# A change to a kernel

A Trainium2 kernel in raw Bass. Each change is traced through the code before it is run; then its result is given, and at the end why.

## The inputs

From the reference program:

~~~python
D_MODEL = 1024
BATCH = 1
SEQ = 256
DEPTH = 2
N_MIXERS = 2
N_HGRN_LAYERS = (DEPTH + 1) // 2
N_DSA_LAYERS = DEPTH // 2
HGRN_EXPAND = 128
HGRN_HEADS = D_MODEL // HGRN_EXPAND
HGRN_DK = HGRN_EXPAND
HGRN_DV = D_MODEL // HGRN_HEADS
HGRN_CHUNK = 32
ATT_HEADS = 16
ATT_HEAD_DIM = D_MODEL // ATT_HEADS
ATT_KV_HEADS = 2
ATT_GROUP = ATT_HEADS // ATT_KV_HEADS
IDX_HEADS = 8
IDX_HEAD_DIM = 64
TOPK_MAX = 256
Q_BLOCK = 128
DSA_SPLITS = (ATT_HEADS * ATT_HEAD_DIM, ATT_KV_HEADS * ATT_HEAD_DIM, ATT_KV_HEADS * ATT_HEAD_DIM,
              IDX_HEADS * IDX_HEAD_DIM, IDX_HEAD_DIM, IDX_HEADS)
DSA_IN_WIDTH = sum(DSA_SPLITS)
REL_BUCKETS = 32
REL_MAX_DIST = 128
D_FF = 2816
CONV_WIDTH = 3
EPS = 1e-6
NEG_BIG = -1e30
TINY = 1e-30
N_EVEN = (DEPTH + 1) // 2
N_ODD = DEPTH // 2
N_NORMS = 6
D_FF_2 = ((8 * D_MODEL // 3 + 127) // 128) * 128
FFN_RES = 0.5
SB_HEADS = 8
SB_HEAD_DIM = 64
SB_WIDTH = SB_HEADS * SB_HEAD_DIM
SB_BLOCK = 128
CONV_CH = D_MODEL // 2
def setup_inputs(seed=0):
    out = dict(first_inputs(seed))
    for name, value in second_inputs(seed + 1).items():
        if name != "x":
            out[name + "_2"] = value
    return out
def setup_inputs(seed=0):
    import zlib
    import numpy as np
    out = dict(_drawn_inputs(seed))
    spreads = {}
    factors = {'gla_b_gate_2': 8.0}
    for name, (base, spread) in spreads.items():
        noise = np.random.default_rng([zlib.crc32(name.encode()), seed]).standard_normal(out[name].shape)
        drawn = base * np.exp(spread * noise) if base else spread * noise
        out[name] = __import__('jax').numpy.asarray(drawn.astype(out[name].dtype))
    for name, factor in factors.items():
        out[name] = (out[name] * factor).astype(out[name].dtype)
    return out
~~~

## The kernel

This version passes the check below. Parts that the changes do not touch are left out, as marked.

~~~python
from contextlib import ExitStack
import math
import numpy as np
import concourse.bass as bass
from concourse import mybir
F32 = mybir.dt.float32
F32R = mybir.dt.float32r
BF16 = mybir.dt.bfloat16
U8 = mybir.dt.uint8
ALU = mybir.AluOpType
ACT = mybir.ActivationFunctionType
AX_X = mybir.AxisListType.X
P = 128
D = 1024
SEQ = 256
NTB = SEQ // P
NK = D // P
FF = 2816
SLAB = 256
NF = FF // SLAB
RING = 4
# ... lines 22 to 28 left out
ATT_HEADS = 16
IDX_HEADS = 8
# ... lines 31 to 47 left out
EACH = [slice(c, c + 1, 1) for c in range(NK)]
PAIRS = [slice(c, c + 2, 1) for c in range(0, NK, 2)]
HYB_QK = ((0, 0), (1, 2), (2, 1), (3, 3))
HYB_INPUT, HYB_GATE = 6 * SLAB, 8 * SLAB
# ... lines 52 to 58 stand in the diff
HALF_K = NK // 2
HGRN_PAIRS = ((0, 1), (2, 3), (0, 1), (2, 3))
GLA_PAIRS = ((3, 0), (1, 2), (3, 0))
NEXT_PIECES = (2, 2, 1, 2, 1)
HGRN_OUT, DSA_OUT, HYB_OUT, GLA_OUT = (2, 3, 0, 1), (0, 1, 2, 3), (0, 1, 2, 3), (1, 2, 3, 0)
FFN_SLOTS = [(2, 3, 0, 1), (0, 1, 2, 3), (2, 3, 0, 1), (0, 1, 2, 3), (2, 3, 0, 1), (1, 2, 3, 0)]
AT_BANKS, HEADS_BANK, TURNED_BANK = ((0, 1), (2, 3)), (0, 4), 6
IDENT, CAUSAL, STRICT, TRI, ONES, ONEHOT, ZEROS = 0, 128, 256, 384, 512, 640, 1024
# ... lines 67 to 93 left out
    def __call__(self, sem, more=1):
        self.n[sem] = self.n.get(sem, 0) + more
        return self.n[sem]
class Uses:
    def __init__(self):
        self.uses = [0] * RING
        self.dmas = [0] * RING
    def take(self, slot, dmas=1):
        u = self.uses[slot]
        self.uses[slot] += 1
        self.dmas[slot] += 16 * dmas
        return u, self.dmas[slot]
# ... lines 106 to 108 left out
def build(nc, A, out):
    with ExitStack() as ctx:
        def sb(name, shape, dt=F32):
            return ctx.enter_context(nc.sbuf_tensor(name, shape, dt))
        def sem(name):
            return ctx.enter_context(nc.semaphore(name))
        raw = [sb(f"raw{s}", [P, 2048]) for s in range(RING)]
        w_hi = [sb(f"w_hi{s}", [P, 2048], F32R) for s in range(RING)]
        w_lo = [sb(f"w_lo{s}", [P, 2048], F32R) for s in range(RING)]
# ... lines 118 to 128 left out
        ps = ctx.enter_context(nc.psum_tensor("ps", [P, 8, 512], F32))
        bias_dram = nc.dram_tensor("bias_rows", (ATT_HEADS, BIAS_ROWS, DISTS), F32, kind="Internal").ap()
        ident = const[:, IDENT:IDENT + P]
# ... lines 132 to 151 left out
        def words(a, n):
            return arena[:, a:a + n]
# ... lines 154 to 163 left out
        for name, src in [
            ("attn_norm", A["attn_norm"].rearrange("l (c p) -> (l c) p", p=P)),
            ("ffn_norm", A["ffn_norm"].rearrange("l (c p) -> (l c) p", p=P)),
            ("hgrn_gate_norm", A["hgrn_gate_norm"]),
            ("hgrn_lower_bounds", A["hgrn_lower_bounds"].rearrange("l (c p) -> (l c) p", p=P)),
            ("norm_g_2", A["norm_g_2"].rearrange("l g (c p) -> (l g c) p", p=P)),
# ... lines 170 to 196 left out
        hi_done = [sem(f"hi_done{s}") for s in range(RING)]
        slab_ready = [sem(f"slab_ready{s}") for s in range(RING)]
        slab_used = [sem(f"slab_used{s}") for s in range(RING)]
# ... lines 200 to 209 left out
        xn_ready, turned, x_hi_done, x_ready = sem("xn_ready"), sem("turned"), sem("x_hi_done"), sem("x_ready")
        proj_free = [sem(f"proj_free{s}") for s in range(RING)]
# ... lines 212 to 230 left out
        gate_rank, gate_mm, gate_x, gate_ln = sem("gate_rank"), sem("gate_mm"), sem("gate_x"), sem("gate_ln")
# ... lines 232 to 237 stand in the diff
            sem("sb_z"), sem("sb_min"), sem("sb_ln"), sem("sb_sp"), sem("sb_rest"), sem("sb_w"), sem("sb_pv"))
# ... lines 239 to 244 left out
        def col_slab(w, c0, n=SLAB):
            return w[:, bass.ds(c0, n)].rearrange("(c p) n -> p c n", p=P)
        def row_slab(w, r0):
            return w[bass.ds(r0, SLAB), :].rearrange("(c p) n -> p c n", p=P)
        def raw_cols(s, a=0, n=SLAB):
            return raw[s][:, :].rearrange("p (c n) -> p c n", c=NK)[:, :, a:a + n]
        def raw_rows(s):
            return raw[s][:, :].rearrange("p (c n) -> p c n", c=2)
        def wide_slab(w, c0, part):
# ... lines 254 to 259 stand in the diff
                    for g in range(2)]
# ... lines 261 to 263 left out
        FFNS = [ffn_w[0], ffn_w[1], ffn1_w[0], ffn2_w[0], ffn1_w[1], ffn2_w[1]]
        hgrn_in, hgrn_out = A["hgrn_w_in"][0], A["hgrn_w_out"][0]
# ... lines 266 to 272 stand in the diff
                k=words(8192, 2048), decay=words(10240, 2048), qt=words(12288, 2048), scores=words(14336, 2048),
                cross=words(2048, 1024), sq=[words(10240, 1024), words(11264, 1024)], near=words(11264, 1024))
        def gla_views():
            return dict(
                q=words(0, 1024), k=words(1024, 1024), v=proj[:, 4:8, :], gate=words(4096, 2048),
                x=words(6656, 1024), f=words(6656, 1024), decay=words(8704, 1024), e=words(9728, 1024),
                qt=words(10752, 1024), scores=words(12800, 1024), cross=words(13824, 512),
# ... lines 280 to 289 stand in the diff
                mask=words(6144, 512).rearrange("p (b s) -> p b s", b=2),
# ... lines 291 to 322 left out
        def turned_chunks(tb, g, base=4):
# ... lines 324 to 333 left out
        def _(sp):
            ring = Uses()
            def load(slot, pieces):
                u, _ = ring.take(slot, len(pieces))
                sp.wait_ge(slab_ready[slot], u + 1)
                for dst, src in pieces:
                    sp.dma_start(dst, src).then_inc(raw_full[slot], 16)
# ... lines 341 to 358 left out
            def load_out(w, slots, order):
                for s in order:
                    load(s, [(raw_rows(s), row_slab(w, slots.index(s) * SLAB))])
# ... lines 362 to 383 left out
            def load_ffn(f):
# ... lines 385 to 391 left out
                with sp.Fori(0, NF - 2) as i:
                    sp.wait_ge(slab_ready[c], i + (ring.uses[c] + 1))
                    sp.dma_start(raw_cols(c), col_slab(up, i * SLAB + 2 * SLAB)).then_inc(raw_full[c], 16)
                    sp.wait_ge(slab_ready[d], i + (ring.uses[d] + 1))
                    sp.dma_start(raw_cols(d), col_slab(up, i * SLAB + (FF + 2 * SLAB))).then_inc(raw_full[d], 16)
                    sp.wait_ge(slab_ready[a], i + (ring.uses[a] + 1))
# ... lines 398 to 405 left out
            for p0, t, k, src in row_src[1:]:
                sp.dma_start(rows[p0:p0 + k, t, :], src).then_inc(rows_in, 16)
# ... lines 408 to 412 left out
            load_four_columns(hgrn_in, 0, 1)
# ... lines 414 to 432 stand in the diff
            for c in range(CONV_CHUNKS):
                s = 2 + c % 2
                load(s, [(raw_cols(s, at, P), col_slab(hyb_in, col0 + c * P, P)) for at, col0 in ((0, HYB_INPUT), (P, HYB_GATE))])
            for s, col0 in HYB_QK:
                load(s, [(raw_cols(s), col_slab(hyb_in, col0 * SLAB))])
# ... lines 438 to 455 left out
        def _(pool):
            ring = Uses()
            def low(slot, u):
                pool.wait_ge(hi_done[slot], u + 1)
                pool.tensor_tensor(w_lo[slot][:, :], raw[slot][:, :], w_hi[slot][:, :].bitcast(F32), ALU.subtract)\
                    .then_inc(slab_ready[slot], 1)
            def low_one(slot):
                u, _ = ring.take(slot)
                low(slot, u)
# ... lines 465 to 470 left out
            def ffn_elsewhere(f):
# ... lines 472 to 474 left out
                ring.skip(c, NF - 1)
                ring.skip(d, NF - 1)
            pool.memset(eps_col, EPS).then_inc(eps_set, 1)
            pool.memset(zeros, 0.0).then_inc(zeros_set, 1)
            ring.skip(0, 4)
# ... lines 480 to 486 stand in the diff
            for tb in range(NTB):
# ... lines 488 to 490 left out
                for g in range(0, ATT_HEADS, 4):
                    S = (tb + 1) * P
# ... lines 493 to 499 stand in the diff
            for s in range(RING):
                ring.skip(s, 1)
            for s in (2, 3, 0, 1, 2, 3):
                low_one(s)
# ... lines 504 to 508 left out
            for j in range(POOL_TAPS):
                k = CONV_TAPS - POOL_TAPS + j
                src, w = hyb["pad"][:, c, k:k + SEQ], col("conv_dw_w_2", k * 4 + c)
                if j == 0:
                    pool.tensor_scalar(more, src, w, None, ALU.mult).then_inc(cv_more, 1)
                else:
                    if j > 1:
                        pool.wait_ge(cv_more, j)
                    pool.tensor_scalar(product, src, w, None, ALU.mult).then_inc(cv_product, 1)
# ... lines 518 to 524 left out
        def _(act):
            ring, want = Uses(), Tally()
            made = [0] * RING
# ... lines 528 to 539 stand in the diff
                    act.wait_ge(raw_full[slot], full)
                    act.wait_ge(slab_used[slot], u + 1)
                at = slice(0, cut) if part == 0 else slice(cut, 2048)
                ins = act.activation(w_hi[slot][:, at], raw[slot][:, at], ACT.Copy)
                if part == 1:
                    ins.then_inc(hi_done[slot], 1)
# ... lines 546 to 553 left out
            def all_copied():
                for s in range(RING):
                    act.wait_ge(proj_free[s], made[s] + 1)
            def evacuate(s, dst, scale=1.0, func=ACT.Copy, bank=None):
                act.wait_ge(slab_used[s], ring.uses[s] + 1)
                ins = act.activation(dst, ps[:, 4 + s if bank is None else bank, :], func, scale=scale).then_inc(proj_free[s], 1)
                made[s] += 1
                return ins
            def evacuate_pair(pair, dst, func=ACT.Copy, banks=None):
                act.wait_ge(slab_used[pair[1]], ring.uses[pair[1]] + 1)
                for tb, s in enumerate(pair):
                    src = ps[:, 4 + s if banks is None else banks[tb], :].rearrange("p (j c) -> p j c", j=2)
                    act.activation(dst[:, :, tb * SLAB:tb * SLAB + SLAB], src, func).then_inc(proj_free[s], 1)
# ... lines 567 to 616 left out
            def ffn(conv, f_conv, f):
                a, b_, c_, d = FFN_SLOTS[f]
# ... lines 619 to 652 left out
                def first_taps(g, i):
                    for b in range(2):
# ... lines 655 to 657 left out
                        act.activation(ff_c[:, b, g, :], ff_u[:, b, g, :], ACT.Identity, bias=cols[:, bass.ds(cb, 1)],
                                       scale=cols[:, bass.ds(c, 1)]).then_inc(first_tap[g][b], 1)
# ... lines 660 to 717 left out
                ring.skip(a, NF - 1)
                ring.skip(c_, NF - 2)
# ... lines 720 to 726 stand in the diff
                    gates(NF - 1)
                    ups(NF - 1)
# ... lines 729 to 735 stand in the diff
            act.dma_start(rows[p0:p0 + k, t, :], src).then_inc(first_in, 16)
# ... lines 737 to 740 left out
            def columns(a, z, times):
                act.wait_ge(rows_turned, times)
                act.activation(cols[:, a:z], ps[:, 0:2, :].rearrange("p b n -> p (b n)")[:, a:z], ACT.Copy).then_inc(cols_ready, 1)
# ... lines 744 to 794 left out
            def normed_ffn(f, norm, updates, conv=False, f_conv=0, after_out=True, last=None, half=False, gain=None, first=True):
                a, b_, c_, _ = FFN_SLOTS[f]
# ... lines 797 to 830 left out
            high_one(2)
# ... lines 832 to 840 stand in the diff
            q_words = words(0, 2048).rearrange("p (s n) -> p s n", s=RING)
# ... lines 842 to 845 left out
                index_relu(bank)
# ... lines 847 to 860 stand in the diff
            high_one(3)
            UNITS = NTB * ATT_HEADS
            def exps(n):
                S = (n // ATT_HEADS + 1) * P
                act.wait_ge(at_max, n + 1)
                logit = dsa["a"][n // 2 % 4][:, n % 2, 0:S]
                act.activation(logit, logit, ACT.Exp, scale=-1.0,
                               bias=dsa["att_min"][:, n:n + 1], accum_out=dsa["att_sum"][:, n:n + 1]).then_inc(at_exp, 1)
# ... lines 869 to 1022 left out
        def _(dve):
# ... lines 1024 to 1027 left out
            def link(ins):
                ins.then_inc(dve_step, 1)
                dve.wait_ge(dve_step, want(dve_step))
            def flat(bank, n=1):
                return ps[:, bank:bank + n, :].rearrange("p b n -> p (b n)")
            def copy_product(s, at, parts=(P, 512), scale=1.0, bank=None):
                used[s] += 1
                made[s] += 1
                dve.wait_ge(slab_used[s], used[s] + 1)
                dst, src = arena[0:parts[0], at:at + parts[1]], ps[0:parts[0], 4 + s if bank is None else bank, 0:parts[1]]
                dve.tensor_scalar(dst, src, scale, None, ALU.mult).then_inc(proj_free[s], 1)
# ... lines 1039 to 1075 left out
            def scaled_block(tb, between=lambda: None, eps_added=False):
                if not eps_added:
                    add_eps(tb, EPS)
                between()
                r = inverse_rms(tb)
                for half in range(2):
                    at = slice(half * 512, half * 512 + 512)
                    dve.tensor_scalar(xn[:, tb, at], h[:, tb, at], r, None, ALU.mult).then_inc(xn_ready, 1)
# ... lines 1084 to 1098 left out
            def gain_half(tb, last, eps, half):
# ... lines 1100 to 1106 left out
                dve.tensor_tensor(xn[:, tb, at], flat(2 * tb + half), gain_row[:, at], ALU.mult).then_inc(y_gained, 1)
# ... lines 1108 to 1129 left out
                final_half(tb, 1)
# ... lines 1131 to 1140 stand in the diff
                if part == 0:
                    u, _ = lows.take(slot)
                    dve.wait_ge(hi_done[slot], u + 1)
# ... lines 1144 to 1151 stand in the diff
                ins = dve.tensor_tensor(w_lo[slot][:, at], raw[slot][:, at], w_hi[slot][:, at].bitcast(F32), ALU.subtract)
                if piece == 3:
                    ins.then_inc(slab_ready[slot], 1)
            def low_half(slot, part):
                at = slice(part * 1024, part * 1024 + 1024)
                if part == 0:
                    dve.wait_ge(gate_high, 1)
                else:
                    u, _ = lows.take(slot)
                    dve.wait_ge(hi_done[slot], u + 1)
# ... lines 1162 to 1166 left out
            def residual_ffn(f, norm, out_slots, normed=False, first=True):
# ... lines 1168 to 1190 left out
                scaled_block(1, eps_added=not first)
                split_normed(1, *norm)
            def after_ffn(f, norm, normed=False, early=None):
# ... lines 1194 to 1207 stand in the diff
                    add_normed_block(0)
                    scaled_block(0, lambda: low_part(d, 1))
# ... lines 1210 to 1218 left out
            def ffn(conv, f_conv, f):
                a, b_, c_, d = FFN_SLOTS[f]
# ... lines 1221 to 1224 left out
                def low(slot, u):
                    dve.wait_ge(hi_done[slot], u)
                    dve.tensor_tensor(w_lo[slot][:, :], raw[slot][:, :], w_hi[slot][:, :].bitcast(F32), ALU.subtract)\
                        .then_inc(slab_ready[slot], 1)
                def gated(i, b, up):
# ... lines 1230 to 1232 left out
                    dve.tensor_tensor(ff_g[:, b, :], ff_s[:, b, :], up, ALU.mult).then_inc(gt_done[b], 1)
# ... lines 1234 to 1324 left out
                lows.skip(c_, NF - 2)
                lows.skip(d, NF - 2)
                lows.skip(a, NF - 2)
                low_one(b_)
                if conv:
# ... lines 1330 to 1336 stand in the diff
                used[a] += NF
                used[b_] += 2
                used[c_] += NF - 1
# ... lines 1340 to 1344 left out
            def linear_attention(la, H, dv, groups, gains, value_lows, elsewhere, low_after, last_lows):
# ... lines 1346 to 1358 left out
                def masked(n, g):
# ... lines 1360 to 1364 left out
                    src = ps[:, 2 * (n % 2) + g, 0:H * 64].rearrange("p (b n m) -> p b n m", b=H, m=m)
# ... lines 1366 to 1491 left out
            for s in range(RING):
# ... lines 1493 to 1497 left out
                dve.wait_ge(proj_free[s], made[s] + 1)
# ... lines 1499 to 1509 left out
            ffn(True, 0, 0)
# ... lines 1511 to 1535 stand in the diff
                for hd in range(IDX_HEADS):
                    w = dsa["w_scaled"][:, tb * IDX_HEADS + hd:tb * IDX_HEADS + hd + 1]
                    bank, at = (2 * (1 + hd // 4) + hd % 2, hd // 2 % 2) if tb else (hd % 2, hd // 2)
                    dve.wait_ge(ix_relu, bank + 1)
                    r = dsa["relu"][:, bank, at * S:at * S + S]
                    if hd == 0:
                        dve.tensor_scalar(score, r, w, None, ALU.mult).then_inc(ix_acc, 1)
                    else:
                        dve.wait_ge(ix_acc, tb * IDX_HEADS + hd)
                        dve.scalar_tensor_tensor(score, r, w, score, ALU.mult, ALU.add).then_inc(ix_acc, 1)
            low_one(0)
            dve.wait_ge(ix_acc, NTB * IDX_HEADS)
            for tb in range(NTB):
                S = (tb + 1) * P
# ... lines 1550 to 1552 left out
                rest, src = dsa["rest"][:, 0:S], score
                for _ in range(TOP_K // 8):
                    link(dve.max(top8, src))
                    link(dve.match_replace(rest, top8, src, TAKEN))
                    src = rest
# ... lines 1558 to 1560 left out
                dve.tensor_tensor(diag, diag, const[:, CAUSAL:CAUSAL + P], ALU.subtract).then_inc(at_mask, 1)
            UNITS = NTB * ATT_HEADS
            def logits(n):
                tb, hd = divmod(n, ATT_HEADS)
                S = (tb + 1) * P
# ... lines 1566 to 1575 left out
            def copy_turned(pair):
                S = (pair // (ATT_HEADS // 2) + 1) * P
# ... lines 1578 to 1771 left out
        def _(pe):
            used, made, want = [0] * RING, [0] * RING, Tally()
            def three(out_ap, a, b, start, stop):
                (a_hi, a_lo), (b_hi, b_lo) = a, b
                pe.matmul(out_ap, a_hi, b_hi, start=start, stop=False, skip_group_check=True)
                pe.matmul(out_ap, a_hi, b_lo, start=False, stop=False, skip_group_check=True)
                return pe.matmul(out_ap, a_lo, b_hi, start=False, stop=stop, skip_group_check=True)
            def with_high(out_ap, a_hi, b, start):
                b_hi, b_lo = b
                pe.matmul(out_ap, a_hi, b_hi, start=start, stop=False, skip_group_check=True)
                pe.matmul(out_ap, a_hi, b_lo, start=False, stop=False, skip_group_check=True)
            def with_low(out_ap, a_lo, b_hi, stop):
                return pe.matmul(out_ap, a_lo, b_hi, start=False, stop=stop, skip_group_check=True)
            def weights(s, a, n):
                return w_hi[s][:, a:a + n], w_lo[s][:, a:a + n]
            def acts(k, a=0, n=SEQ):
                return x_hi[:, k, a:a + n], x_lo[:, k, a:a + n]
            def features(s, bank, a, n, at, fresh=None, halves_at=None):
                out_ap = ps[0:n, bank, at:at + SEQ]
                for k0 in range(0, NK, 2):
                    if halves_at is not None and k0 == HALF_K:
                        pe.wait_ge(slab_ready[s], halves_at)
                    if fresh is None:
                        for k in (k0, k0 + 1):
                            ins = three(out_ap, weights(s, k * SLAB + a, n), acts(k), k == 0, k == NK - 1)
                        continue
                    if bank >= 4:
                        pe.wait_ge(x_ready, fresh + 2 * (bank - 4) + 2)
                    for k in (k0, k0 + 1):
                        pe.wait_ge(x_hi_done, fresh + k + 1)
                        for j, w in enumerate(weights(s, k * SLAB + a, n)):
                            pe.matmul(out_ap, w, x_hi[:, k, :], start=k == 0 and j == 0, stop=False, skip_group_check=True)
                    for k in (k0, k0 + 1):
                        pe.wait_ge(x_ready, fresh + k + 1)
# ... lines 1806 to 1822 stand in the diff
            def project_four(how, n, fresh=None):
                with pe.Fori(0, n) as i:
                    for s in range(RING):
                        pe.wait_ge(slab_ready[s], i + (used[s] + 2))
                        pe.wait_ge(proj_free[s], i + (made[s] + 1))
                        (how(s) if s or fresh is None else how(s, fresh)).then_inc(slab_used[s], 1)
# ... lines 1829 to 1831 left out
            def begin(s):
                pe.wait_ge(slab_ready[s], used[s] + 2)
                pe.wait_ge(proj_free[s], made[s] + 1)
                used[s] += 1
                made[s] += 1
# ... lines 1837 to 1848 stand in the diff
                        k = part * HALF_K + kk
# ... lines 1850 to 1864 stand in the diff
                    if part == 0:
                        for q in pair:
# ... lines 1867 to 1873 stand in the diff
                for s in range(RING):
                    pe.wait_ge(proj_free[s], made[s] + 1)
            def x_new(n=NK):
                return want(x_ready, n) - n
            def x_split(n=NK):
                pe.wait_ge(x_ready, want(x_ready, n))
# ... lines 1880 to 1883 left out
            def turn_block(tb, base=4):
                for c in range(NK):
                    if c % 4 == 0:
                        pe.wait_ge(xn_ready, want(xn_ready))
                    at = tb * SEQ + c % 2 * P
                    ins = pe.transpose(ps[:, base + c // 2, at:at + P], xn[:, tb, c * P:c * P + P], ident)
                    if c % 2 == 1:
                        ins.then_inc(turned, 1)
            def project_block(slots, need, tb, ks, at={}, begin=0, end=NK - 1):
                for k in ks:
                    s, kk = slots[k // 2], k % 2
# ... lines 1895 to 1898 left out
                    banks = [ps[:, 2 * tb + half, :] for half in range(2)]
# ... lines 1900 to 1931 left out
            def ffn(f, late=False, before_end=lambda: None):
                a, b_, c_, d = FFN_SLOTS[f]
                q0, s0, conv = f * NF, sums_before(f), f < 2
                x0, x1 = x_new(), x_new()
# ... lines 1936 to 2157 left out
            pe.wait_ge(proj_free[0], made[0] + 1)
# ... lines 2159 to 2164 left out
            project_four(feature_slab, 1)
            la = hgrn_views()
            linear_attention(la, HG_HEADS, P, [(pair, part, tb) for pair in HGRN_PAIRS for part in range(2) for tb in range(NTB)], 2,
                             (2,) * len(LEVELS))
# ... lines 2169 to 2183 stand in the diff
                per = 512 // S
                if pair == 2:
                    pe.wait_ge(ix_relu, 2)
                for i in range(per):
                    for odd in range(2):
                        hd = (max(pair - 1, 0) * per + i) * 2 + odd
                        ins = pe.matmul(ps[:, 2 * pair % 4 + odd, i * S:i * S + S],
                                        dsa["qi"][odd * 64:odd * 64 + 64, hd // 2, tb * P:tb * P + P],
                                        dsa["ki"][odd * 64:odd * 64 + 64, 0:S], start=True, stop=True, skip_group_check=True)
# ... lines 2193 to 2195 left out
            begin(0)
# ... lines 2197 to 2209 stand in the diff
            PAIRS_IN_BLOCK = ATT_HEADS // 2
            def queries_keys(pair):
                tb, c = divmod(pair, PAIRS_IN_BLOCK)
                S = (tb + 1) * P
# ... lines 2214 to 2216 left out
                if c == 2 * (RING - 1):
                    pe.wait_ge(proj_free[0], made[0] + 1)
# ... lines 2219 to 2225 stand in the diff
            def turn_probs(pair):
                tb = pair // PAIRS_IN_BLOCK
# ... lines 2228 to 2235 left out
            def values(pair):
                tb, c = divmod(pair, PAIRS_IN_BLOCK)
                if pair == 0:
                    pe.wait_ge(proj_free[0], made[0] + 1)
# ... lines 2240 to 2287 left out
            for l in range(2):
                turn_block(0)
                if l == 0:
                    hyb = hyb_views()
                    x0, x1 = x_new(), x_new()
# ... lines 2293 to 2320 left out
                    def stick_logits(pair):
                        queries, keys, banks = [], [], []
# ... lines 2323 to 2449 left out
~~~

## The check

Each version is built for the chip and then run in the instruction-level simulator with its race detector on. The run must end, and the outputs must be finite and agree with the reference within bounds. A version can fail by a data race, a semaphore race, a deadlock, NaN or inf, wrong values, a read of memory that it has not written, or a refusal by the build. The simulator fills memory that was never written with NaN and refuses most reads of bytes that still belong to an earlier tile.

## Change 1, to the kernel above

~~~diff
--- before.py
+++ after.py
@@ -52,7 +52,8 @@
 GATE_BANK, INPUT_BANK = (2, 4, 2, 4), (3, 6, 3, 6)
 GLA_REST = (0, 1, 2, 3)
 FIRST_BANK = 2
-DSA_QUERIES, DSA_KEYS = ((0, 0), (1, 1), (3, 2), (0, 3)), 2
+DSA_QUERIES = ((0, 0), (1, 1), (3, 2), (0, 3))
+KEY_COLS, KEYS_BANK = 256 + 64 + IDX_HEADS, (2, 3)
 CROSS_BANK = {HG_HEADS: 4, GLA_HEADS: 5}
 WIDE = 2 * SLAB
 SECOND = 1
@@ -232,6 +233,7 @@
         gate_log, gate_decay = sem("gate_log"), sem("gate_decay")
         ix_dots, ix_relu, ix_acc = sem("ix_dots"), sem("ix_relu"), sem("ix_acc")
         la_products, la_diagonal = sem("la_products"), sem("la_diagonal")
+        keys_turned, keys_in = sem("keys_turned"), sem("keys_in")
         at_mask, at_bias, at_qk, at_max, at_exp, at_tr, at_pt, at_pv = (
             sem("at_mask"), sem("at_bias"), sem("at_qk"), sem("at_max"), sem("at_exp"), sem("at_tr"), sem("at_pt"), sem("at_pv"))
         sb_z, sb_min, sb_ln, sb_sp, sb_rest, sb_w, sb_pv = (
@@ -254,6 +256,8 @@
             return w[part * 512:part * 512 + 512, bass.ds(c0, WIDE)].rearrange("(c p) n -> p c n", p=P)
         def raw_wide(s):
             return raw[s][:, :].rearrange("p (c n) -> p c n", c=HALF_K)
+        def raw_keys(s):
+            return raw[s][:, 0:HALF_K * KEY_COLS].rearrange("p (c n) -> p c n", c=HALF_K)
         def gate_up_pieces(up, part, s):
             rows_, to = up[part * 512:part * 512 + 512, :], raw_wide(s)
             return [(to[:, :, g * SLAB:g * SLAB + SLAB], rows_[:, g * FF:g * FF + SLAB].rearrange("(c p) n -> p c n", p=P))
@@ -266,7 +270,7 @@
         dsa_in, dsa_out = A["dsa_w_in"][0], A["dsa_w_out"][0]
         hyb_in, hyb_out = A["hyb_w_in_2"][0], A["hyb_w_out_2"][0]
         gla_in, gla_out = A["gla_w_in_2"][0], A["gla_w_out_2"][0]
-        DSA_K, DSA_V, DSA_QI, DSA_KI, DSA_W = 1024, 1152, 1280, 1792, 1856
+        DSA_K, DSA_QI, DSA_KI = 1024, 1280, 1792
         def hgrn_views():
             return dict(
                 q=words(0, 2048), f=words(2048, 2048), v=proj[:, 8:12, :], gate=words(6144, 2048),
@@ -280,10 +284,11 @@
                 sq=[words(6656, 1024), words(7680, 1024)], near=words(9728, 512), rank=proj[0:GATE_RANK, 12, 0:SEQ])
         def dsa_views():
             return dict(
-                q=words(0, 2048).rearrange("p (c t) -> p c t", t=SEQ), k=words(14336, 1024).rearrange("p (g j t) -> p g j t", g=2, t=SEQ),
+                q=words(0, 2048).rearrange("p (c t) -> p c t", t=SEQ), k=words(3840, 512).rearrange("p (g t) -> p g t", t=SEQ),
+                k_twice=words(6656, 768).rearrange("p (b g j n) -> p b g j n", b=NTB, g=3, j=2),
                 qi=words(2560, 1024).rearrange("p (c t) -> p c t", t=SEQ), ki=words(3584, SEQ),
-                v=words(3584 + SEQ, SEQ).rearrange("p (b n) -> p b n", b=NTB), w=words(4096, 16),
-                w_scaled=words(4112, 16), att_min=words(4128, 32), att_sum=words(4160, 32), att_inv=words(4192, 32),
+                v=words(2048, 256).rearrange("p (b n) -> p b n", b=NTB),
+                w_scaled=words(4496, 16), att_min=words(4512, 32), att_sum=words(4544, 32), att_inv=words(4576, 32),
                 relu=words(12288, 6 * 512).rearrange("p (b s) -> p b s", b=6),
                 bias_0=words(12288, ATT_HEADS * P).rearrange("p (h c) -> p h c", h=ATT_HEADS),
                 score=words(5120, 512).rearrange("p (b s) -> p b s", b=2), rest=words(5632, SEQ),
@@ -414,19 +419,15 @@
             load_four_wide(hgrn_in, 2 * D, 2)
             load_out(hgrn_out, HGRN_OUT, range(RING))
             load_ffn_and_bias(0)
-            ki = dsa_in[:, DSA_KI:DSA_KI + 64].rearrange("(c p) n -> p c n", p=P)
-            load(0, [(raw_cols(0, 0, IDX_HEADS), col_slab(dsa_in, DSA_W, IDX_HEADS)),
-                     (raw_cols(0, IDX_HEADS, P), col_slab(dsa_in, DSA_V, P))])
-            load(1, [(raw_cols(1, 0, 64), ki), (raw_cols(1, 64, 64), ki)])
+            for part in range(2):
+                rows_ = dsa_in[part * 512:part * 512 + 512, :]
+                load(part, [(raw_keys(part)[:, :, at:at + n], rows_[:, col0:col0 + n].rearrange("(c p) n -> p c n", p=P))
+                            for at, col0, n in ((0, DSA_K, 256), (256, DSA_KI, 64 + IDX_HEADS))])
             load(2, [(raw_cols(2), col_slab(dsa_in, DSA_QI))])
             load(3, [(raw_cols(3), col_slab(dsa_in, DSA_QI + SLAB))])
-            k0, k1 = (dsa_in[:, DSA_K + 64 * j:DSA_K + 64 * j + 64].rearrange("(c p) n -> p c n", p=P) for j in range(2))
-            for s, part in DSA_QUERIES[:2]:
+            for s, part in DSA_QUERIES:
                 load(s, [(raw_cols(s), col_slab(dsa_in, part * SLAB))])
-            load(DSA_KEYS, [(raw_cols(DSA_KEYS, 64 * j, 64), k) for j, k in enumerate([k0, k0, k1, k1])])
-            for s, part in DSA_QUERIES[2:]:
-                load(s, [(raw_cols(s), col_slab(dsa_in, part * SLAB))])
-            load_out(dsa_out, DSA_OUT, DSA_OUT[1:] + DSA_OUT[:1])
+            load_out(dsa_out, DSA_OUT, (2, 1, 3, 0))
             load_ffn(1)
             load_ffn(2)
             load_wide_pair(hyb_in, 4 * SLAB, (0, 1))
@@ -480,7 +481,7 @@
             for s in range(1, RING):
                 ring.skip(s, 5)
             ffn_elsewhere(0)
-            for s, n in enumerate((3, 2, 2, 2)):
+            for s, n in enumerate((3, 2, 1, 2)):
                 ring.skip(s, n)
             pool.wait_ge(bias_in, 16 * (P // BIAS_ROWS))
             dsa = dsa_views()
@@ -493,7 +494,7 @@
                     dst = bias_x[:, g:g + 4, :] if tb else dsa["bias_0"][:, g:g + 4, :]
                     pool.tensor_tensor(dst, bias_x[:, g:g + 4, SEQ - S:SEQ],
                                        dsa["mask"][:, tb, 0:S].unsqueeze(1).broadcast_to([P, 4, S]), ALU.add).then_inc(at_bias, 1)
-            for s in (1, 2, 3, 0):
+            for s in (2, 1, 3, 0):
                 low_one(s)
             ffn_elsewhere(1)
             ffn_elsewhere(2)
@@ -528,12 +529,12 @@
             def link(ins):
                 ins.then_inc(act_step, 1)
                 act.wait_ge(act_step, want(act_step))
-            def high(slot, u, full):
+            def high(slot, u, full, n=2048):
                 act.wait_ge(raw_full[slot], full)
                 act.wait_ge(slab_used[slot], u + 1)
-                act.activation(w_hi[slot][:, :], raw[slot][:, :], ACT.Copy).then_inc(hi_done[slot], 1)
-            def high_one(slot, dmas=1):
-                high(slot, *ring.take(slot, dmas))
+                act.activation(w_hi[slot][:, 0:n], raw[slot][:, 0:n], ACT.Copy).then_inc(hi_done[slot], 1)
+            def high_one(slot, dmas=1, n=2048):
+                high(slot, *ring.take(slot, dmas), n)
             def high_part(slot, part, cut=1024, dmas=1, first_done=None):
                 if part == 0:
                     u, full = ring.take(slot, dmas)
@@ -720,7 +721,7 @@
                 ring.skip(d, NF - 2)
                 high_one(b_)
                 if f < len(FFNS) - 1:
-                    high_one(c_, NEXT_PIECES[f])
+                    high_one(c_, NEXT_PIECES[f], HALF_K * KEY_COLS if f == 0 else 2048)
                 if conv:
                     alone(NF - 1, True)
                 else:
@@ -729,7 +730,7 @@
                     split(0, NF - 1, True)
                     split(1, NF - 1, True)
                 if f < len(FFNS) - 1:
-                    high_one(d, NEXT_PIECES[f])
+                    high_one(d, NEXT_PIECES[f], HALF_K * KEY_COLS if f == 0 else 2048)
                 preload(ACT.Sqrt)
             act.dma_start(ident, A["shape_const"][:, IDENT:IDENT + P]).then_inc(first_in, 16)
             p0, t, k, src = row_src[0]
@@ -832,9 +833,14 @@
             high_one(3)
             for s in range(RING):
                 made[s] += 1
-            for s in range(RING):
-                high_one(s, 4 if s == DSA_KEYS else 1)
             dsa = dsa_views()
+            high_one(0)
+            high_one(1)
+            act.wait_ge(keys_turned, 1)
+            act.activation(dsa["ki"], ps[:, KEYS_BANK[1], 0:SEQ], ACT.Copy).then_inc(keys_in, 1)
+            act.activation(dsa["k"].rearrange("p g t -> p (g t)"), ps[:, KEYS_BANK[0], :], ACT.Copy, scale=-64 ** -0.5)\
+                .then_inc(keys_in, 1)
+            high_one(3)
             def index_relu(bank):
                 act.wait_ge(ix_dots, bank + 1)
                 act.activation(dsa["relu"][:, bank, :], ps[:, bank % 4, :], ACT.Relu).then_inc(ix_relu, 1)
@@ -847,14 +853,6 @@
             high_one(0)
             evacuate(1, q_words[:, 1, :])
             high_one(1)
-            act.wait_ge(ix_acc, NTB * IDX_HEADS)
-            act.wait_ge(slab_used[DSA_KEYS], ring.uses[DSA_KEYS] + 1)
-            for j in range(2):
-                half = slice(64 * j, 64 * j + 64)
-                ins = act.activation(dsa["k"][half, :, j, :], ps[half, 4 + DSA_KEYS, :].rearrange("p (g t) -> p g t", t=SEQ),
-                                     ACT.Copy, scale=-64 ** -0.5)
-            ins.then_inc(proj_free[DSA_KEYS], 1)
-            made[DSA_KEYS] += 1
             high_one(2)
             evacuate(3, q_words[:, 2, :])
             preload(ACT.Exp)
@@ -1131,10 +1129,10 @@
             def out_used():
                 for s in range(RING):
                     used[s] += 1
-            def low_one(slot):
+            def low_one(slot, n=2048):
                 u, _ = lows.take(slot)
                 dve.wait_ge(hi_done[slot], u + 1)
-                dve.tensor_tensor(w_lo[slot][:, :], raw[slot][:, :], w_hi[slot][:, :].bitcast(F32), ALU.subtract)\
+                dve.tensor_tensor(w_lo[slot][:, 0:n], raw[slot][:, 0:n], w_hi[slot][:, 0:n].bitcast(F32), ALU.subtract)\
                     .then_inc(slab_ready[slot], 1)
             def low_part(slot, part):
                 at = slice(0, 1280) if part == 0 else slice(1280, 2048)
@@ -1144,8 +1142,8 @@
                 ins = dve.tensor_tensor(w_lo[slot][:, at], raw[slot][:, at], w_hi[slot][:, at].bitcast(F32), ALU.subtract)
                 if part == 1:
                     ins.then_inc(slab_ready[slot], 1)
-            def low_piece(slot, piece):
-                at = slice(piece * 512, piece * 512 + 512)
+            def low_piece(slot, piece, n=512):
+                at = slice(piece * n, piece * n + n)
                 if piece == 0:
                     u, _ = lows.take(slot)
                     dve.wait_ge(hi_done[slot], u + 1)
@@ -1194,14 +1192,12 @@
                 last, d = FFN_SLOTS[f][1], FFN_SLOTS[f][3]
                 if not normed:
                     add_block(0, last)
-                    low_piece(d, 0)
-                    scaled_block(0, lambda: low_piece(d, 1))
+                    low_piece(d, 2, KEY_COLS)
+                    scaled_block(0, lambda: low_piece(d, 3, KEY_COLS))
                     add_half(1, last, 0)
                     split_normed(0, *norm, {4: lambda: add_half(1, last, 1)})
                     scaled_block(1)
-                    low_piece(d, 2)
                     split_normed(1, *norm)
-                    low_piece(d, 3)
                 else:
                     dve.wait_ge(gain_in, want(gain_in, 16))
                     gain_block(0, last, 4.0 * EPS)
@@ -1330,7 +1326,11 @@
                     body(NF - 1, 0, 2, True)
                 else:
                     last_body(NF - 1)
-                if f < len(FFNS) - 1:
+                if f == 0:
+                    low_one(c_, HALF_K * KEY_COLS)
+                    low_piece(d, 0, KEY_COLS)
+                    low_piece(d, 1, KEY_COLS)
+                elif f < len(FFNS) - 1:
                     low_one(c_)
                     if f > 1:
                         low_part(d, 0)
@@ -1511,25 +1511,27 @@
             after_ffn(0, ("attn_norm", 1))
             low_one(2)
             dsa = dsa_views()
-            used[0] += 1
-            made[0] += 1
-            dve.wait_ge(slab_used[0], used[0] + 1)
-            weights_values = ps[:, 0, 0:NTB * (IDX_HEADS + P)].rearrange("p (b n) -> p b n", b=NTB)
-            dve.tensor_copy(dsa["w"].rearrange("p (b n) -> p b n", b=NTB), weights_values[:, :, 0:IDX_HEADS])
-            dve.tensor_copy(dsa["v"], weights_values[:, :, IDX_HEADS:IDX_HEADS + P]).then_inc(proj_free[0], 1)
+            for s in range(2):
+                used[s] += 1
+                made[s] += 1
+            dve.wait_ge(slab_used[1], used[1] + 1)
+            for tb in range(NTB):
+                at = ps[:, tb, 0:KEY_COLS]
+                dve.tensor_copy(dsa["k_twice"][:, tb, 0:2], at[:, 0:P].rearrange("p (g n) -> p g n", g=2).unsqueeze(2).broadcast_to([P, 2, 2, 64]))
+                dve.tensor_copy(dsa["k_twice"][:, tb, 2], at[:, SLAB:SLAB + 64].unsqueeze(1).broadcast_to([P, 2, 64]))
+                dve.tensor_copy(dsa["v"][:, tb, :], at[:, P:SLAB])
+                dve.tensor_scalar(dsa["w_scaled"][:, tb * IDX_HEADS:tb * IDX_HEADS + IDX_HEADS], at[:, SLAB + 64:KEY_COLS],
+                                  IDX_HEADS ** -0.5 * 64 ** -0.5, None, ALU.mult).then_inc(proj_free[tb], 1)
             low_one(3)
-            copy_product(1, 3584, (P, SEQ), bank=1)
             low_one(0)
             low_one(1)
             copy_product(2, 2560)
-            low_one(2)
             copy_product(3, 3072)
             low_one(3)
             all_copied()
-            for s in (0, 1, 2, 3, 0):
+            for s in (0, 1, 3, 0):
                 used[s] += 1
                 made[s] += 1
-            link(dve.tensor_scalar(dsa["w_scaled"], dsa["w"], IDX_HEADS ** -0.5 * 64 ** -0.5, None, ALU.mult))
             for tb in range(NTB):
                 S = (tb + 1) * P
                 score = dsa["score"][:, tb, 0:S]
@@ -1806,17 +1808,6 @@
                         ins = pe.matmul(out_ap, weights(s, k * SLAB + a, n)[0], x_lo[:, k, :], start=False, stop=k == NK - 1,
                                         skip_group_check=True)
                 return ins
-            def tokens(s, bank, a, n, at, blocks, fresh):
-                for tb in blocks:
-                    out_ap = ps[:, bank, at + tb * n:at + tb * n + n]
-                    for k0 in range(0, NK, 2):
-                        for k in (k0, k0 + 1):
-                            pe.wait_ge(x_hi_done, fresh + k + 1)
-                            with_high(out_ap, acts(k, tb * P, P)[0], weights(s, k * SLAB + a, n), k == 0)
-                        for k in (k0, k0 + 1):
-                            pe.wait_ge(x_ready, fresh + k + 1)
-                            ins = with_low(out_ap, acts(k, tb * P, P)[1], weights(s, k * SLAB + a, n)[0], k == NK - 1)
-                return ins
             def feature_slab(s, fresh=None):
                 features(s, 4 + s, 0, P, 0, fresh)
                 return features(s, 4 + s, P, P, SEQ)
@@ -1837,12 +1828,12 @@
             def project(how, s):
                 begin(s)
                 how(s).then_inc(slab_used[s], 1)
-            def tokens_wide(s, bank, tb, part, fresh=None, turn_at=None):
-                out_ap = ps[:, bank, :]
+            def tokens_wide(s, bank, tb, part, fresh=None, turn_at=None, wide=WIDE):
+                out_ap = ps[:, bank, 0:wide]
                 if fresh is None:
                     for kk in range(HALF_K):
                         k = part * HALF_K + kk
-                        ins = three(out_ap, acts(k, tb * P, P), weights(s, kk * WIDE, WIDE), k == 0, k == NK - 1)
+                        ins = three(out_ap, acts(k, tb * P, P), weights(s, kk * wide, wide), k == 0, k == NK - 1)
                     return ins
                 for k0 in range(0, HALF_K, 2):
                     for kk in (k0, k0 + 1):
@@ -1850,15 +1841,15 @@
                         pe.wait_ge(x_hi_done, fresh + k + 1)
                         if k == turn_at:
                             turn_block(1)
-                        with_high(out_ap, acts(k, tb * P, P)[0], weights(s, kk * WIDE, WIDE), k == 0)
+                        with_high(out_ap, acts(k, tb * P, P)[0], weights(s, kk * wide, wide), k == 0)
                         if k == NK - 1 and turn_at == NK:
                             turn_block(1)
                     for kk in (k0, k0 + 1):
                         k = part * HALF_K + kk
                         pe.wait_ge(x_ready, fresh + k + 1)
-                        ins = with_low(out_ap, acts(k, tb * P, P)[1], weights(s, kk * WIDE, WIDE)[0], k == NK - 1)
+                        ins = with_low(out_ap, acts(k, tb * P, P)[1], weights(s, kk * wide, wide)[0], k == NK - 1)
                 return ins
-            def token_part(pair, part, tb, fresh=None, banks=None, turn_at=None):
+            def token_part(pair, part, tb, fresh=None, banks=None, turn_at=None, wide=WIDE):
                 s = pair[part]
                 if tb == 0:
                     pe.wait_ge(slab_ready[s], used[s] + 2)
@@ -1867,7 +1858,7 @@
                             pe.wait_ge(proj_free[q], made[q] + 1)
                     used[s] += 1
                     made[s] += 1
-                ins = tokens_wide(s, 4 + pair[tb] if banks is None else banks[tb], tb, part, fresh, turn_at)
+                ins = tokens_wide(s, 4 + pair[tb] if banks is None else banks[tb], tb, part, fresh, turn_at, wide)
                 if tb == NTB - 1:
                     ins.then_inc(slab_used[s], 1)
             def all_copied():
@@ -2169,15 +2160,23 @@
             project_out_turned(HGRN_OUT, PAIRS, 7)
             ffn(0, False, lambda: turn_block(0))
             x0, x1 = x_new(), x_new()
-            begin(0)
-            tokens(0, 0, 0, IDX_HEADS + P, 0, [0], x0)
-            turn_block(1)
-            tokens(0, 0, 0, IDX_HEADS + P, 0, [1], x1).then_inc(slab_used[0], 1)
-            begin(1)
-            features(1, 1, 0, P, 0).then_inc(slab_used[1], 1)
-            for s in (2, 3):
-                project(feature_slab, s)
+            for part in range(2):
+                token_part((0, 1), part, 0, x0, (0, 1), NK, KEY_COLS)
+            for part in range(2):
+                token_part((0, 1), part, 1, x1, (0, 1), None, KEY_COLS)
+            project(feature_slab, 2)
             dsa = dsa_views()
+            def turn_keys(bank, at, src):
+                return pe.transpose(ps[:, bank, at:at + P], src.rearrange("p j n -> p (j n)"), ident)
+            for s in range(2):
+                pe.wait_ge(proj_free[s], made[s] + 1)
+            for tb in range(NTB):
+                turn_keys(KEYS_BANK[1], tb * P, dsa["k_twice"][:, tb, 2])
+            for g in range(2):
+                for tb in range(NTB):
+                    ins = turn_keys(KEYS_BANK[0], g * SEQ + tb * P, dsa["k_twice"][:, tb, g])
+            ins.then_inc(keys_turned, 1)
+            project(feature_slab, 3)
             def index_dots(pair):
                 tb = min(pair, 1)
                 S = (tb + 1) * P
@@ -2197,13 +2196,14 @@
             features(0, 4, 0, P, 0)
             for s in range(RING):
                 pe.wait_ge(proj_free[s], copied[s] + 1)
+            pe.wait_ge(keys_in, 2)
             index_dots(0)
             index_dots(1)
             features(0, 4, P, P, SEQ).then_inc(slab_used[0], 1)
             index_dots(2)
-            for s in (1, 2, 3):
+            for s in (1, 3):
                 project(feature_slab, s)
-            for s in (0, DSA_KEYS):
+            for s in range(2):
                 pe.wait_ge(proj_free[s], made[s] + 1)
             pe.wait_ge(ix_relu, 6)
             UNITS = NTB * ATT_HEADS
@@ -2219,7 +2219,7 @@
                 for j in range(2):
                     rows_of = slice(64 * j, 64 * j + 64)
                     ins = pe.matmul(ps[:, AT_BANKS[group % 2][j], at:at + S], dsa["q"][rows_of, c, tb * P:tb * P + P],
-                                    dsa["k"][rows_of, c // (PAIRS_IN_BLOCK // 2), j, 0:S], start=True, stop=True,
+                                    dsa["k"][rows_of, c // (PAIRS_IN_BLOCK // 2), 0:S], start=True, stop=True,
                                     skip_group_check=True)
                 if pair % 2 == 1:
                     ins.then_inc(at_qk, 1)
~~~

### Trace

1. Hunks in order.
 - Constants: `KEY_COLS` = 256+64+8 = 328, `KEYS_BANK` = (2, 3). `DSA_KEYS` goes.
 - Semaphores: `keys_turned` and `keys_in` are new.
 - `raw_keys`: 4×328 = 1312 words of a slot.
 - `dsa_views`: `k` moves to 3840, `k_twice` is new at 6656, `v` moves to 2048, `w` goes, the small views move to 4496 and up.
 - SP: keys, values, index key and weights load into slots 0 and 1. The separate key slab goes. The output order becomes 2, 1, 3, 0.
 - Pool: skips (3,2,1,2), lows in order 2, 1, 3, 0.
 - ACT: width arguments, and two PSUM copies that raise `keys_in`. The `k` evacuation goes.
 - DVE: widths in `low_one` and `low_piece`, changes in `after_ffn` and the tail of `ffn`, and new copies from banks 0 and 1.
 - PE: `tokens` goes, `tokens_wide` gains `wide`, six transposes are new, and waits and the `k` index change.

2. Columns. The source has K at 1024..1151, V at 1152..1279, KI at 1792..1855 and W at 1856..1863. The loads place 1024..1279 at 0..255 and 1792..1863 at 256..327. DVE reads K at 0:128, V at 128:256, KI at 256:320 and W at 320:328. All four agree. `dsa_in[part * 512:...]` gives four chunks per part, and PE uses k = part*4+kk with weights at kk*328, so the last weight word is 1311. Both halves load with two DMAs. FFN 0 has c_=0 and d=1, and `NEXT_PIECES[0]` is 2, so the `raw_full` counts match.

3. Is every low word written? `low_one(c_, 1312)` covers slot 0. Slot 1 gets pieces 0 and 1 in `ffn(0)` and pieces 2 and 3 in `after_ffn`: 0..327, 328..655, 656..983, 984..1311. Piece 0 takes the slot and waits on `hi_done`. Piece 3 increments `slab_ready[1]` once, on the same engine. No word is read unwritten.

4. Does the unconditional `low_piece(d, 2, KEY_COLS)` hurt another FFN? The printed caller is `after_ffn(0, ("attn_norm", 1))`. With f=1 in the same branch, pieces 0 and 1 would be missing, and DVE would read `w_hi[3]` with no `hi_done` wait. The lines that finish FFN 1 on DVE are left out. `low_piece` keeps its default of 512, although every printed call passes 328, which fits other callers. This stays a risk, not a finding.

5. Slot counts, from the key slabs to before the output slabs. SP loads 0,1,2,3 and then 0,1,3,0, which is 3, 2, 1 and 2 uses. DVE lows are slot 0 in `ffn`, then q0 and q3 (3 in all); slot 1 in pieces, then once (2); slot 2 once; slot 3 twice. Pool skips (3,2,1,2). DVE's added `used` is one each for 0 and 1, one each from `copy_product` for 2 and 3, then (0,1,3,0): 3, 2, 1, 2. These agree.

6. Deadlock? ACT `high_one(0)` and `high_one(1)` need `slab_used`, raised at the last token part of each half. ACT then waits for `keys_turned`. PE needs slot 2 (`low_one(2)` stands before the DVE wait on `slab_used[1]`) and `proj_free[0..1]`, raised by DVE right after those token parts. DVE's `low_one(3)` needs only the earlier high of slot 3. PE then projects 3, ACT's `high_one(3)` passes, and DVE's last `low_one(3)` follows. For output slabs ACT makes 1 and then 2 while Pool wants 2 and then 1. Neither high needs Pool's low of the other, so this closes.

7. Token loop. tb 0 part 0 waits for slot 0, `proj_free[0]` and `proj_free[1]`, and sets start at k=0 in bank 0. Part 1 continues with k=4..7. At k=7 `turn_block(1)` writes banks 4..7 in columns 256 and up. Can it meet a split of block 0 still reading those banks? High reads are done by `x_hi_done` up to k=7. DVE's `split_normed(0, ...)` precedes `scaled_block(1)`, whose `xn_ready` the turn awaits. tb 1 opens bank 1 with its own start and raises `slab_used[0]`, then `slab_used[1]`. The Trainium skill's PSUM page has `first_mm` clear only its own bank, so the groups do not disturb each other. 328 fp32 words fit one bank.

8. DVE copies. `slab_used[1]` covers both banks, because matmuls complete in program order. The destination is [P,2,2,64] from a broadcast of the same shape. The index key goes to [P,2,64]. Each op has one PSUM input and an SBUF output. `proj_free[tb]` sits on the last op of each block, after the copies on the same queue. `w_scaled` is later a pointer scalar on the same engine, and the skill's Vector page warns that DRAIN does not cover that. The removed `link` was its wait, but `all_copied()` now waits `proj_free[0]` and `proj_free[1]`, which the `w_scaled` writes themselves raise. It closes.

9. Transposes. Bank 3 gets tb 0 at 0 and tb 1 at 128. Bank 2 gets 0, 128, 256 and 384. Input is [128,128] F32 at words 6656..7423, waited through `proj_free`. Banks 2 and 3 were read by DVE for FFN 0's block 1 in `add_half(1, ...)`, before `scaled_block(1)` and hence before x1 completed. Duplicating over j puts the same 64 features on partitions 0..63 and 64..127, so `dsa["k"][rows_of, g, 0:S]` suits both halves. The copy scale equals the removed one.

10. After the keys. `pe.wait_ge(keys_in, 2)` stands before `index_dots(0)`. It orders reads of `ki` and `k` after the ACT writes, and frees banks 2 and 3 before `index_dots(1)` overwrites them. Banks 0 and 1 are freed by `proj_free`. Each new semaphore has one incrementing engine, and both thresholds are totals. `for s in range(2)` drops the wait for `DSA_KEYS`, whose slab is gone.

11. Layout. q 0..2047, v 2048..2303, qi 2560..3583, ki 3584..3839, k 3840..4351, `w_scaled` 4496..4511, min, sum and inv up to 4607, score 5120..5631, rest 5632..5887, mask 6144..6655, `k_twice` 6656..7423. None overlap. `top8` and some other views are in lines left out. The small views skip 4352..4495, room for such a tile.

12. Weighing. Printed counts, banks, column maps and orderings close. The riskiest new access is ACT's early copy of banks 2 and 3 into `ki` and `k`, closed by `pe.wait_ge(keys_in, 2)`. What remains is the FFN 1 caller of the shortened branch, which would be a data race on `w_hi[3]` if it exists. The forecast is a pass, with moderate confidence.

Verdict before the run: it passes the check (chance of passing: 62 in 100).

### Result

The version passed the check. It also gave the right result on a Trainium2 chip.

## Why change 1 passed

A near version deadlocked:

~~~text
DeadlockException: Deadlock detected!
simulate(): machine quiescent with 29 timeline(s) still parked — deadlock:
  core 0 I-1061: parked on SemWait { wait: SyncWait { sync_type: semaphore, id: 141, ant_name: Some("turned"), wait_mode: sem_ge_imm, wait_value: Some(29), wait_reg: None }, receive_overhead_ns: 8 }
  core 0 I-232: parked on SemWait { wait: SyncWait { sync_type: semaphore, id: 109, ant_name: Some("slab_ready1"), wait_mode: sem_ge_imm, wait_value: Some(17), wait_reg: None }, receive_overhead_ns: 0 }
[cut]
~~~

From that version to this one (the hunks that bear on the fault; 5 others are left out):

~~~diff
--- before.py
+++ after.py
@@ -1193,12 +1193,10 @@
                 if not normed:
                     add_block(0, last)
-                    low_piece(d, 0)
-                    scaled_block(0, lambda: low_piece(d, 1))
+                    low_piece(d, 2, KEY_COLS)
+                    scaled_block(0, lambda: low_piece(d, 3, KEY_COLS))
                     add_half(1, last, 0)
                     split_normed(0, *norm, {4: lambda: add_half(1, last, 1)})
                     scaled_block(1)
-                    low_piece(d, 2)
                     split_normed(1, *norm)
-                    low_piece(d, 3)
                 else:
                     dve.wait_ge(gain_in, want(gain_in, 16))
@@ -1329,5 +1327,9 @@
                 else:
                     last_body(NF - 1)
-                if f < len(FFNS) - 1:
+                if f == 0:
+                    low_one(c_, HALF_K * KEY_COLS)
+                    low_piece(d, 0, KEY_COLS)
+                    low_piece(d, 1, KEY_COLS)
+                elif f < len(FFNS) - 1:
                     low_one(c_)
                     if f > 1:
~~~

PE now projects both token blocks from the two key half-slabs, and block 1 is turned inside block 0's second half. `token_part((0, 1), part, 0, x0, (0, 1), NK, KEY_COLS)` with part 1 first waits `pe.wait_ge(slab_ready[s], used[s] + 2)` for slot 1. Only then does it reach `turn_block(1)`, at k = 7 after that chunk's high products. DVE must therefore raise `slab_ready[1]` before anything that needs block 1 turned.

It does: pieces 0 and 1 are made in `ffn`, and `low_piece(d, 2, KEY_COLS)` and the piece 3 call run before `split_normed(0, ...)`. Piece 3 carries the increment.

The near version issued `low_piece(d, 3)` after `split_normed(1, *norm)`. That split needs `turned` from `turn_block(1)`, which stands behind PE's slot 1 wait. The message shows both ends: `turned` at 29 and `slab_ready1` at 17. The printed counts give 5 earlier uses and NF - 1 = 10 for slot d = 1, so used is 15 and the wait is 17, the key half. That I-1061 is the split's side is likely, since the message names no engine. The rule comes from the code: each engine's queue stops at a wait, so the increment must precede work that depends on the waiter.

The trace in hindsight. The forecast was right. Step 3 came nearest to deciding it: it placed pieces 2 and 3 in `after_ffn` with one increment on `slab_ready[1]`. Step 7 placed `turn_block(1)` at k = 7 of part 1. The two were never joined: step 7 named part 0's waits but not part 1's wait on slot 1, and step 6 tested other cycles only. Step 12 named the copies of banks 2 and 3 as the riskiest access, not this order. Steps 4 and 11 rested on left-out lines; the run shows no race from an FFN 1 caller and no clash of views in this version.

To carry over. When a projection is split over two slabs and another block's transposes sit inside the second slab's part, check that the engine that readies that slab does so before it waits for those transposes.
